# A change to a kernel

A Trainium2 kernel in Tile. Each change is traced through the code before it is run; then its result is given, and at the end why.

## The inputs

From the reference program:

~~~python
D_MODEL = 1024
BATCH = 1
SEQ = 2048
DEPTH = 1
CHUNK = 64
D_PLE = 256
BRANCH_W = 512
D_MIX = 3 * BRANCH_W
RWKV_HEADS = 8
RWKV_HEAD_DIM = BRANCH_W // RWKV_HEADS
DECAY_LORA = 64
ICLR_LORA = 64
RWKV_GN_EPS = 64e-5
S5_GROUP = 16
S5_GROUPS = BRANCH_W // S5_GROUP
S5_STATE = 64
LRU_BLOCKS = 8
LRU_BLOCK_DIM = BRANCH_W // LRU_BLOCKS
CONV_WIDTH = 4
LRU_C = 8.0
NORM_EPS = 1e-6
RWKV_SHIFT_W = 3 * BRANCH_W + DECAY_LORA + ICLR_LORA
SPLITS = [RWKV_SHIFT_W,
          RWKV_SHIFT_W + BRANCH_W,
          RWKV_SHIFT_W + 2 * BRANCH_W,
          RWKV_SHIFT_W + 3 * BRANCH_W,
          RWKV_SHIFT_W + 4 * BRANCH_W]
D_IN = RWKV_SHIFT_W + 5 * BRANCH_W
kernel_name = "hymba_rwkv7_s5_rglru_ple"
_first_inputs = setup_inputs
~~~

The reference program's inputs, by name, type and shape:

~~~text
x: float32 [1, 2048, 1024]
p: float32 [1, 1, 2048, 256]
norm_g: float32 [1, 1024]
w_in: float32 [1, 1024, 4224]
rwkv_mu: float32 [1, 1664]
rwkv_w0: float32 [1, 512]
rwkv_w2: float32 [1, 64, 512]
rwkv_a0: float32 [1, 512]
rwkv_a2: float32 [1, 64, 512]
rwkv_k_k: float32 [1, 512]
rwkv_k_a: float32 [1, 512]
rwkv_r_k: float32 [1, 8, 64]
rwkv_ln_w: float32 [1, 512]
rwkv_ln_b: float32 [1, 512]
s5_a_re: float32 [1, 32, 64]
s5_a_im: float32 [1, 32, 64]
s5_log_dt: float32 [1, 32]
s5_b_re: float32 [1, 32, 64, 16]
s5_b_im: float32 [1, 32, 64, 16]
s5_c_re: float32 [1, 32, 16, 64]
s5_c_im: float32 [1, 32, 16, 64]
s5_d: float32 [1, 512]
s5_glu_w: float32 [1, 512, 512]
s5_glu_b: float32 [1, 512]
lru_conv_w: float32 [1, 4, 512]
lru_conv_b: float32 [1, 512]
lru_wa: float32 [1, 8, 64, 64]
lru_ba: float32 [1, 512]
lru_wx: float32 [1, 8, 64, 64]
lru_bx: float32 [1, 512]
lru_lambda: float32 [1, 512]
w_out: float32 [1, 1536, 1024]
ple_w: float32 [1, 256, 1024]
ple_norm_g: float32 [1, 1024]
ple_gate_w: float32 [1, 1024, 1024]
final_norm_g: float32 [1024]
~~~

## The kernel

This version passes the check below. Parts that the changes do not touch are left out, as marked.

~~~python
import itertools
import math
from contextlib import ExitStack
import concourse.bass as bass
import concourse.tile as tile
from concourse import mybir
from concourse.masks import make_identity
from concourse._compat import with_exitstack
F32 = mybir.dt.float32
F32R = mybir.dt.float32r
I32 = mybir.dt.int32
AF = mybir.ActivationFunctionType
ALU = mybir.AluOpType
PSUM = bass.MemoryType.PSUM
DRAM = bass.MemoryType.DRAM
P = 128
D = 1024
W = 512
HALF = 1024
TB = 512
C = 64
NCH = TB // C
KD = D // P
CT = W // P
T5 = 8
EPS = 1e-6
GN_EPS = 64e-5
DECAY = math.exp(-0.5)
TWO_PI = 2.0 * math.pi
MAGIC = 12582912.0
O_K, O_V, O_LORA = 512, 1024, 1536
O_GRW, O_U, O_GS5, O_X, O_GLRU = 1664, 2176, 2688, 3200, 3712
@with_exitstack
def hymba_layer(ctx: ExitStack, tc: tile.TileContext, x, p, norm_g, w_in,
# ... lines 35 to 39 left out
    V, A, G, T = nc.vector, nc.scalar, nc.gpsimd, nc.tensor
    SEQ = x.shape[1]
    NH = SEQ // HALF
    NBLK = HALF // TB
    NT = SEQ // P
    NC5 = SEQ // T5
    x2, out2, p2d = x[0], out[0], p[0, 0]
    dram = ctx.enter_context(tc.tile_pool(name="dram", bufs=1, space=DRAM))
    const = ctx.enter_context(tc.tile_pool(name="const", bufs=1))
    psum = ctx.enter_context(tc.tile_pool(name="psum", bufs=2, space=PSUM))
    Yd = dram.tile([NT, P, 8, P], F32, name="Yd")
    Ys = dram.tile([NT, P, 4, P], F32, name="Ys")
    Hd = dram.tile([SEQ, D], F32, name="Hd")
    Ud = dram.tile([W, T5, NC5], F32, name="Ud")
    Gd = dram.tile([CT, P, SEQ], F32, name="Gd")
    Zd = dram.tile([W, T5, NC5], F32, name="Zd")
    def pmm(bufs=3):
        return psum.tile([P, 512], F32, tag="mm", name="ps_mm", bufs=bufs)
    def pprep():
        return psum.tile([P, 512], F32, tag="prep", name="ps_prep", bufs=2)
    def plate():
        return psum.tile([P, 512], F32, tag="late", name="ps_late", bufs=1)
    def tt(out, a, b, op):
        V.tensor_tensor(out=out, in0=a, in1=b, op=op)
    def mul(out, a, b):
        tt(out, a, b, ALU.mult)
    def add(out, a, b):
        tt(out, a, b, ALU.add)
    def sub(out, a, b):
        tt(out, a, b, ALU.subtract)
    def ts(out, a, s1, op0, s2=None, op1=None):
        if op1 is None:
            V.tensor_scalar(out=out, in0=a, scalar1=s1, scalar2=None, op0=op0)
        else:
            V.tensor_scalar(out=out, in0=a, scalar1=s1, scalar2=s2, op0=op0, op1=op1)
    def stt(out, a, s, b, op0, op1):
        V.scalar_tensor_tensor(out=out, in0=a, scalar=s, in1=b, op0=op0, op1=op1)
    def act(out, in_, func, scale=1.0, bias=0.0):
        A.activation(out=out, in_=in_, func=func, scale=scale, bias=bias)
    def split(hi, lo, raw, src):
        nc.sync.dma_start(out=raw, in_=src)
        A.copy(out=hi, in_=raw)
        sub(lo, raw, hi.bitcast(F32))
    def rsqrt(pool, v, n, tag):
        y = pool.tile([P, n], F32, tag=tag + "y", name=tag + "y", bufs=2)
        G.tensor_tensor(out=y, in0=v, in1=mhalf.broadcast_to([P, n]), op=ALU.pow)
        return y
    ident = const.tile([P, P], F32, name="ident")
    make_identity(nc, ident)
    mhalf = const.tile([P, 1], F32, name="mhalf")
    G.memset(mhalf, -0.5)
    def select(t, pattern, cm, base, op, fill):
        G.affine_select(out=t, in_=t, pattern=pattern, compare_op=op, fill=fill, base=base, channel_multiplier=cm)
    blk = const.tile([P, P], F32, name="blk")
# ... lines 94 to 96 left out
    sel = const.tile([P, 2], F32, name="sel")
# ... lines 98 to 100 left out
    cmask = const.tile([P, TB], F32, name="cmask")
    G.memset(cmask, 1.0)
    G.memset(cmask.rearrange("p (c t) -> p c t", t=C)[:, :, 0:1], 0.0)
    cen = const.tile([P, 64], F32, name="cen")
    add(cen, ident[:, 0:64], ident[:, 64:128])
    ts(cen, cen, 1.0 / 64, ALU.subtract)
    gm = const.tile([P, P], F32, name="gm")
    G.memset(gm, 1.0)
    for r in range(2):
        for q, op in ((0, ALU.is_gt), (1, ALU.is_ge)):
            select(gm[64 * r:64 * r + 64, 64 * q:64 * q + 64], [[1, 64]], -1, 0, op, 0.0)
    xi0 = const.tile([P, 8, 32], F32, name="xi0")
    V.memset(xi0, 0.0)
    V.tensor_reduce(out=xi0[:, 0, 0:4], in_=ident.rearrange("p (j q) -> p q j", q=4), op=ALU.add, axis=mybir.AxisListType.X)
    for i in range(1, 8):
        V.tensor_copy(out=xi0[:, i, 4 * i:4 * i + 4], in_=xi0[:, 0, 0:4])
    rows = []
    with tc.tile_pool(name="setup", bufs=1) as sp:
        stage = sp.tile([P, P], F32, name="stage")
        V.memset(stage, 0.0)
        off = {}
        def row(name, ap, n):
            off[name] = (sum(r[1] for r in rows), n)
            rows.append((name, n))
            o = off[name][0]
            nc.sync.dma_start(out=stage[o:o + n, :], in_=ap)
# ... lines 127 to 135 left out
        T.transpose(out=pst[:, 0:P], in_=stage, identity=ident)
        pc = const.tile([P, P], F32, name="pc")
        V.tensor_copy(out=pc, in_=pst[:, 0:P])
    def col(name, i, n=1):
        o = off[name][0] + i
        return pc[:, o:o + n]
    dc = const.tile([P, 64], F32, name="dc")
# ... lines 143 to 150 left out
    with tc.tile_pool(name="spl", bufs=1) as sp:
        lam = col("lam", 0, 4)
        e = sp.tile([P, 4], F32, name="e")
        s = sp.tile([P, 4], F32, name="s")
        s2 = sp.tile([P, 4], F32, name="s2")
        pl = sp.tile([P, 4], F32, name="pl")
        act(e, lam, AF.Abs)
        act(e, e, AF.Exp, scale=-1.0)
        ts(s, e, 2.0, ALU.add)
        V.reciprocal(out=s, in_=s)
# ... lines 161 to 167 left out
        ts(e, lam, -1.0, ALU.mult, 0.0, ALU.max)
        stt(pl, pl, 2.0, e, ALU.mult, ALU.add)
        ts(dc[:, o_sp:o_sp + 4], pl, 8.0, ALU.mult)
        ts(dc[:, o_sm:o_sm + 4], pl, -8.0, ALU.mult)
    def dcol(o, i):
        return dc[:, o + i:o + i + 1]
    wla = const.tile([P, W], F32, name="wla")
    nc.sync.dma_start(out=wla[0:64], in_=rwkv_w2[0])
    nc.sync.dma_start(out=wla[64:128], in_=rwkv_a2[0])
    carry = const.tile([P, 13], F32, name="carry")
    V.memset(carry, 0.0)
    lru_tail = const.tile([P, 4, 3], F32, name="lru_tail")
    V.memset(lru_tail, 0.0)
    lru_h = const.tile([P, 4], F32, name="lru_h")
    V.memset(lru_h, 0.0)
    s_carry = const.tile([P, 4, 64], F32, name="s_carry")
    V.memset(s_carry, 0.0)
    rws, xws = ExitStack(), ExitStack()
    rf = rws.enter_context(tc.tile_pool(name="rf", bufs=1, side="right", reuse_waits="tile"))
    rz = rws.enter_context(tc.tile_pool(name="rz", bufs=1, side="right", reuse_waits="tile"))
    rv = rws.enter_context(tc.tile_pool(name="rv", bufs=1, side="right", reuse_waits="tile"))
    rw = rws.enter_context(tc.tile_pool(name="rw", bufs=1, side="right", reuse_waits="tile"))
    rl = rws.enter_context(tc.tile_pool(name="rl", bufs=1, side="right", reuse_waits="tile"))
    LATE = {"kkr", "gr", "tm", "kb", "uv", "p0", "dl", "bon", "g2", "tc", "pt", "sd"}
    def pool_of(tag):
        return rl if tag in LATE else rf if tag == "tf" else rw
    wpool = xws.enter_context(tc.tile_pool(name="wpool", bufs=2, side="left", reuse_waits="tile"))
    xpool = xws.enter_context(tc.tile_pool(name="xpool", bufs=1, side="left", reuse_waits="tile"))
    def ring(tag, bufs):
        return lambda name: pool_of(tag).tile([P, TB], F32, tag=tag, name=name, bufs=bufs)
    tmp_f, tmp_p, tmp_c = ring("tf", 8), ring("tp", 6), ring("tc", 3)
    def load_xn(half):
        xh, xl = {}, {}
        for blk_i in range(NBLK):
            t0 = half * HALF + blk_i * TB
            xt = {}
            ss = rw.tile([P, 8], F32, tag="xss", name="xss", bufs=2)
            for q in range(4):
                for n in range(2):
                    xt[q, n] = tmp_f("xt")
                    nc.sync.dma_start(out=xt[q, n], in_=x2[t0 + q * P:t0 + (q + 1) * P, n * 512:(n + 1) * 512])
                    junk = pmm()
                    A.activation(out=junk, in_=xt[q, n], func=AF.Square, accum_out=ss[:, 4 * n + q:4 * n + q + 1])
            sv = rw.tile([P, 4], F32, tag="xsv", name="xsv", bufs=2)
            add(sv, ss[:, 0:4], ss[:, 4:8])
            ts(sv, sv, 1.0 / D, ALU.mult, EPS, ALU.add)
            rs = rsqrt(rw, sv, 4, "xr")
            for q in range(4):
                for n in range(2):
                    ts(xt[q, n], xt[q, n], rs[:, q:q + 1], ALU.mult)
            for k in range(KD):
                ps = pmm()
                for q in range(4):
                    T.transpose(out=ps[:, q * P:(q + 1) * P], in_=xt[q, k // 4][:, (k % 4) * P:(k % 4 + 1) * P],
                                identity=ident)
                h = xpool.tile([P, TB], F32R, tag=f"xh{k}_{blk_i}", name="xh")
                l = xpool.tile([P, TB], F32R, tag=f"xl{k}_{blk_i}", name="xl")
                act(h, ps, AF.Copy, scale=col("norm_g", k))
                stt(l, ps, col("norm_g", k), h.bitcast(F32), ALU.mult, ALU.subtract)
                xh[k, blk_i], xl[k, blk_i] = h, l
        return xh, xl
    w_v = w_in[0].rearrange("(k p) n -> p k n", p=P)
    def load_w(c0):
        hi = wpool.tile([P, KD, P], F32R, tag="whi", name="whi", bufs=2)
        lo = wpool.tile([P, KD, P], F32R, tag="wlo", name="wlo", bufs=2)
        for j in range(2):
            raw = wpool.tile([P, KD // 2, P], F32, tag="raw", name="wraw", bufs=3)
            ks = slice(j * KD // 2, (j + 1) * KD // 2)
            split(hi[:, ks], lo[:, ks], raw, w_v[:, ks, c0:c0 + P])
        return hi, lo
    def inproj(xn, w, blk_i):
        xh, xl = xn
        hi, lo = w
        ps = pmm()
        for k in range(KD):
            T.matmul(out=ps, lhsT=hi[:, k], rhs=xh[k, blk_i], start=(k == 0), stop=False)
            T.matmul(out=ps, lhsT=lo[:, k], rhs=xh[k, blk_i], start=False, stop=False)
            T.matmul(out=ps, lhsT=hi[:, k], rhs=xl[k, blk_i], start=False, stop=(k == KD - 1))
        return ps
    def shift(dst, ps, i):
        act(dst, ps, AF.Copy, scale=dcol(o_mu1, i))
        stt(dst[:, 0:1], carry[:, i:i + 1], col("mu", i), dst[:, 0:1], ALU.mult, ALU.add)
        stt(dst[:, 1:TB], ps[:, 0:TB - 1], col("mu", i), dst[:, 1:TB], ALU.mult, ALU.add)
        V.tensor_copy(out=carry[:, i:i + 1], in_=ps[:, TB - 1:TB])
    def gate2(g, ps):
        act(g, ps, AF.Tanh, scale=0.5)
        stt(g, g, 1.0, ps, ALU.add, ALU.mult)
        return g
    def spill_y(y, dst, ct, t0):
        nc.sync.dma_start(out=dst[t0 // P:t0 // P + 4, :, ct, :].rearrange("a c t -> c a t"),
                          in_=y.rearrange("c (a t) -> c a t", t=P))
    def lora(xn):
        w = load_w(O_LORA)
        zl = rz.tile([P, HALF], F32, tag="zl", name="zl", bufs=1)
        for b in range(NBLK):
            z = zl[:, b * TB:(b + 1) * TB]
            shift(z, inproj(xn, w, b), 12)
            act(z[0:64], z[0:64], AF.Tanh)
        return zl
    def rwkv_prep(hp, half, b, z, zl):
        k, r, v = z
        t0 = b * TB
        def wt(tag, shape=None, bufs=1):
            if shape is None:
                return tmp_p(tag)
            return pool_of(tag).tile(shape, F32, tag=tag, name=tag, bufs=bufs)
        ch = lambda t: t.rearrange("p (c t) -> p c t", t=C)
        ps, psa = pprep(), pprep()
        T.matmul(out=ps, lhsT=wla[0:64, hp * P:(hp + 1) * P], rhs=zl[0:64, t0:t0 + TB], start=True, stop=True)
        T.matmul(out=psa, lhsT=wla[64:128, hp * P:(hp + 1) * P], rhs=zl[64:128, t0:t0 + TB], start=True, stop=True)
        s = wt("s")
        act(s, ps, AF.Tanh, scale=0.5, bias=dcol(o_w0, hp))
        ts(s, s, 1.0, ALU.add)
        psl = wt("psl")
        V.tensor_tensor_scan(out=psl, data0=cmask, data1=s, initial=0.0, op0=ALU.mult, op1=ALU.add)
        ep = wt("ep", [P, NCH, C + 1])
        einv = wt("einv")
        V.memset(ep[:, :, 0:1], 1.0)
        act(ep[:, :, 1:C + 1], ch(psl), AF.Exp, scale=-0.5 * DECAY)
        act(einv, psl, AF.Exp, scale=0.5 * DECAY)
        dl = wt("dl", [P, NCH], 2)
        V.tensor_copy(out=dl, in_=ep[:, :, C])
        ta = wt("ta")
        act(ta, psa, AF.Tanh, scale=0.5, bias=dcol(o_a0, hp))
        kk = wt("kk")
        act(kk, k, AF.Copy, scale=col("k_k", hp))
        sq = wt("sq")
        act(sq, kk, AF.Square)
        psn = pprep()
        T.matmul(out=psn[0:2], lhsT=sel, rhs=sq, start=True, stop=True)
        nrow = wt("nrow")
        A.copy(out=nrow[0:2], in_=psn[0:2])
        nd = dram.tile([2, 2, NCH, 32], F32, tag="nd", name="nd", bufs=2)
        for bl in range(2):
            nc.sync.dma_start(out=nd[:, bl], in_=nrow[0:2].rearrange("h (c b t) -> h b c t", b=2, t=32)[:, bl])
        inv = wt("inv", [P, 32], 2)
        nc.sync.dma_start(out=inv, in_=nd.rearrange("h b c t -> (h b c) t").unsqueeze(1).broadcast_to([32, 4, 32]))
        ts(inv, inv, 1e-24, ALU.max)
        V.reciprocal(out=inv, in_=inv)
        kkr = wt("kkr", [P, NCH, 2, C], 2)
        mul(kkr[:, :, 0], ch(kk), ep[:, :, 0:C])
        mul(kkr[:, :, 1], ch(r), ep[:, :, 1:C + 1])
        km = wt("km")
        ts(km, ta, dcol(o_ka2, hp), ALU.mult, dcol(o_ka1, hp), ALU.add)
        mul(km, km, k)
        b2 = wt("b2")
        stt(b2, ta, 1.0, kk, ALU.add, ALU.mult)
        bk = wt("bk", [P, NCH, 2, C])
        for h in range(2):
            hs = slice(64 * h, 64 * h + 64)
            stt(bk[hs, :, h], ch(b2)[hs], 0.5, ch(einv)[hs], ALU.mult, ALU.mult)
            mul(bk[hs, :, 1 - h], ch(km)[hs], ch(einv)[hs])
        stt(r, r, col("r_k", hp), km, ALU.mult, ALU.mult)
        psq = pprep()
        T.matmul(out=psq, lhsT=blk, rhs=r, start=True, stop=True)
        bon = wt("bon", [P, TB], 2)
        mul(bon, psq, v)
        gk = wt("gk", [P, NCH, 2, C], 1)
        gr = wt("gr", [P, NCH, 2, C], 2)
        gd = wt("gd", [P, NCH, 32], 1)
        for dst, j in ((gk, 0), (gr, 1)):
            for h in range(2):
                hs = slice(64 * h, 64 * h + 64)
                ps = pprep()
                for c in range(NCH):
                    T.matmul(out=ps[:, c * C:(c + 1) * C], lhsT=bk[hs, c].rearrange("p a t -> p (a t)"),
                             rhs=kkr[hs, c, j], start=True, stop=True)
                for bl in range(2 if j == 0 else 0):
                    g = slice(64 * h + 32 * bl, 64 * h + 32 * bl + 32)
                    A.copy(out=gd[g], in_=ch(ps)[g, :, 32 * bl:32 * bl + 32])
                mul(dst[:, :, h], ch(ps), gm[:, j * C:(j + 1) * C].unsqueeze(1).broadcast_to([P, NCH, C]))
        kb = wt("kb", [P, NCH, P], 1)
        for q in range(2):
            ps = plate()
            for c in range(4):
                T.transpose(out=ps[:, c * P:(c + 1) * P], in_=bk[:, 4 * q + c].rearrange("p a t -> p (a t)"),
                            identity=ident)
            A.copy(out=kb[:, 4 * q:4 * q + 4], in_=ps.rearrange("p (c t) -> p c t", t=P))
        uv = wt("uv", [P, NCH, 2, C], 2)
        psv = plate()
        for c in range(NCH):
            for h in range(2):
                hs, os = slice(64 * h, 64 * h + 64), slice(64 * (1 - h), 64 * (1 - h) + 64)
                T.matmul(out=psv[os, c * C:(c + 1) * C], lhsT=v[hs, c * C:(c + 1) * C], rhs=cen[hs],
                         start=True, stop=True, tile_position=(64 * h, 64 * (1 - h)))
        for h in range(2):
            os = slice(64 * (1 - h), 64 * (1 - h) + 64)
            A.copy(out=uv[os, :, h], in_=ch(psv)[os])
        psp = plate()
        for c in range(NCH):
            for h in range(2):
                o = 64 * (1 - h)
                T.matmul(out=psp[64 * h:64 * h + 64, c * C:(c + 1) * C], lhsT=gk[o:o + 64, c, h],
                         rhs=uv[o:o + 64, c, h], start=True, stop=True, tile_position=(o, 64 * h))
        p0 = wt("p0", [P, NCH, C], 1)
        A.copy(out=p0, in_=ch(psp))
        ms = wt("ms", [P, 32, 32])
        V.transpose(out=ms.rearrange("p s t -> p t s"),
                    in_=gd.rearrange("p c t -> p t c").unsqueeze(3).broadcast_to([P, 32, NCH, 4]))
        xs = wt("xs", [P, 8, 32])
        mul(xs, xi0, inv.unsqueeze(1).broadcast_to([P, 8, 32]))
        for o, n in ((0, 16), (16, 15)):
            mul(ms[:, o:o + n, o + 1:32], ms[:, o:o + n, o + 1:32], inv[:, o + 1:32].unsqueeze(1).broadcast_to([P, n, 31 - o]))
        for st in range(31):
            ni, n = st // 4 + 1, 31 - st
            tmp = wt("stmp", [P, 8, 32], 2)
            mul(tmp[:, 0:ni, 0:n], xs[:, 0:ni, st:st + 1].broadcast_to([P, ni, n]),
                ms[:, st:st + 1, st + 1:32].broadcast_to([P, ni, n]))
            sub(xs[:, 0:ni, st + 1:32], xs[:, 0:ni, st + 1:32], tmp[:, 0:ni, 0:n])
        tn = wt("stmp", [P, 8, 32], 2).rearrange("p i (c q) -> p i c q", q=4)
        V.transpose(out=tn.rearrange("p i c q -> p i (c q)"), in_=xs)
        tm = wt("tm", [P, NCH, C], 1)
        for h in range(2):
            V.memset(tm[64 * h + 32:64 * h + 64, :, 0:32], 0.0)
            for bl in range(2):
                g = slice(64 * h + 32 * bl, 64 * h + 32 * bl + 32)
                V.transpose(out=tm[g, :, 32 * bl:32 * bl + 32], in_=tn[g].rearrange("p i c q -> p c i q"))
        psc = plate()
        for c in range(NCH):
            for h in range(2):
                o = 64 * h
                T.matmul(out=psc[o + 32:o + 64, 32 * c:32 * c + 32], lhsT=gk[o:o + 32, c, h, 32:64],
                         rhs=tn[o:o + 32, :, c], start=True, stop=True, tile_position=(o, o + 32))
        qn = wt("stmp", [P, 8, 32], 2)
        for h in range(2):
            hs = slice(64 * h + 32, 64 * h + 64)
            A.copy(out=qn[hs], in_=psc[hs, 0:256].rearrange("p (c t) -> p c t", t=32))
        psd = plate()
        for c in range(NCH):
            for h in range(2):
                o = 64 * h
                T.matmul(out=psd[o:o + 32, 32 * c:32 * c + 32], lhsT=qn[o + 32:o + 64, c],
                         rhs=tm[o + 32:o + 64, c, 32:64], start=True, stop=True, tile_position=(o + 32, o))
        for h in range(2):
            hs = slice(64 * h, 64 * h + 32)
            act(tm[hs, :, 32:64], psd[hs, 0:256].rearrange("p (c t) -> p c t", t=32), AF.Copy, scale=-1.0)
        return kkr, gr, tm, kb, uv, p0, dl, bon
    def rwkv_chain(hp, half, b, q_, g2):
        kkr, gr, tm, kb, uv, p0, dl, bon = q_
        def wt(tag, shape=None, bufs=1):
            if shape is None:
                return tmp_c(tag)
            return pool_of(tag).tile(shape, F32, tag=tag, name=tag, bufs=bufs)
        sa = tmp_c("sa").rearrange("p (a b) -> p a b", b=C)
        V.tensor_copy(out=sa[:, 0], in_=s_carry[:, hp])
        for c in range(NCH):
            ps = psum.tile([P, 512], F32, tag="chain", name="ps_chain", bufs=1)
            for h in range(2):
                hs = slice(64 * h, 64 * h + 64)
                T.matmul(out=ps[hs, 0:64], lhsT=kkr[hs, c, 0], rhs=sa[hs, c], start=True, stop=True,
                         tile_position=(64 * h, 64 * h))
            pt = wt("pt", [P, C], 2)
            add(pt, ps[:, 0:64], p0[:, c])
            for h in range(2):
                hs = slice(64 * h, 64 * h + 64)
                T.matmul(out=ps[hs, 64:128], lhsT=tm[hs, c], rhs=pt[hs], start=True, stop=True,
                         tile_position=(64 * h, 64 * h))
            for h in range(2):
                hs = slice(64 * h, 64 * h + 64)
                ts(uv[hs, c, h], ps[hs, 64:128], -1.0, ALU.mult)
            sd = wt("sd", [P, C], 2)
            act(sd, sa[:, c], AF.Copy, scale=dl[:, c:c + 1])
            for h in range(2):
                hs = slice(64 * h, 64 * h + 64)
                T.matmul(out=ps[hs, 128:192], lhsT=kb[:, c, 64 * h:64 * h + 64], rhs=uv[:, c, h], start=True, stop=True,
                         tile_position=(0, 64 * h))
            dst = sa[:, c + 1] if c + 1 < NCH else s_carry[:, hp]
            stt(dst, ps[:, 128:192], dl[:, c:c + 1], sd, ALU.mult, ALU.add)
        psy = psum.tile([P, 512], F32, tag="y", name="ps_y", bufs=1)
        for c in range(NCH):
            for h in range(2):
                hs = slice(64 * h, 64 * h + 64)
                T.matmul(out=psy[hs, c * C:(c + 1) * C], lhsT=sa[hs, c], rhs=kkr[hs, c, 1], start=(c == 0), stop=False,
                         tile_position=(64 * h, 64 * h), skip_group_check=True)
        for c in range(NCH):
            for h in range(2):
                hs = slice(64 * h, 64 * h + 64)
                T.matmul(out=psy[hs, c * C:(c + 1) * C], lhsT=uv[:, c, h], rhs=gr[:, c, h], start=False,
                         stop=True, tile_position=(0, 64 * h), skip_group_check=True)
        rst = wt("rst")
        act(rst, psy, AF.Square)
        psr = plate()
        T.matmul(out=psr, lhsT=blk, rhs=rst, start=True, stop=True)
        rst = wt("rst")
        act(rst, psr, AF.Ln, scale=1.0 / 64, bias=gneps)
        act(rst, rst, AF.Exp, scale=-0.5)
        mul(rst, psy, rst)
        stt(rst, rst, col("ln_w", hp), bon, ALU.mult, ALU.add)
        stt(rst, rst, col("ln_b", hp), g2, ALU.add, ALU.mult)
        spill_y(rst, Yd, hp, half * HALF + b * TB)
    gneps = const.tile([P, 1], F32, name="gneps")
    V.memset(gneps, GN_EPS)
    def rwkv_in(hp, xn):
        zs = [[], []]
        for nm, o, i in (("k", O_K, 4 + hp), ("r", 0, hp), ("v", O_V, 8 + hp)):
            w = load_w(o + hp * P)
            for b in range(NBLK):
                z = (rv if nm == "v" else rz).tile([P, TB], F32, tag="z" + nm, name="z" + nm, bufs=ZB[nm])
                shift(z, inproj(xn, w, b), i)
                zs[b].append(z)
        return zs
    def rwkv_gate(hp, xn):
        w = load_w(O_GRW + hp * P)
        return [gate2(rl.tile([P, TB], F32, tag="g2", name="g2", bufs=2), inproj(xn, w, b)) for b in range(NBLK)]
    ZB = {"k": 2, "r": 2, "v": 3}
    def lru(ct, half, xn):
        def wt(tag, shape=None, bufs=1):
            if shape is None:
                return tmp_f(tag)
            return pool_of(tag).tile(shape, F32, tag=tag, name=tag, bufs=bufs)
        w = load_w(O_X + ct * P)
        wg = load_w(O_GLRU + ct * P)
        wab = rz.tile([P, 2, P], F32, tag="wab", name="wab", bufs=1)
        V.memset(wab, 0.0)
        for q, src in ((0, lru_wa), (1, lru_wx)):
            for b in range(2):
                nc.sync.dma_start(out=wab[64 * b:64 * b + 64, q, 64 * b:64 * b + 64], in_=src[0, 2 * ct + b])
        for b in range(NBLK):
            ps = inproj(xn, w, b)
            xc = wt("xc")
            act(xc, ps, AF.Identity, scale=col("conv_w", 12 + ct), bias=col("conv_b", ct))
            for j in range(3):
                n = 3 - j
                cw = col("conv_w", 4 * j + ct)
                stt(xc[:, n:TB], ps[:, 0:TB - n], cw, xc[:, n:TB], ALU.mult, ALU.add)
                stt(xc[:, 0:n], lru_tail[:, ct, j:3], cw, xc[:, 0:n], ALU.mult, ALU.add)
            V.tensor_copy(out=lru_tail[:, ct], in_=ps[:, TB - 3:TB])
            g2 = gate2(tmp_f("g2"), inproj(xn, wg, b))
            psr, psi = pmm(), pmm()
            T.matmul(out=psr, lhsT=wab[:, 0], rhs=xc, start=True, stop=True)
            T.matmul(out=psi, lhsT=wab[:, 1], rhs=xc, start=True, stop=True)
            r_ = wt("lr")
            act(r_, psr, AF.Sigmoid, bias=col("ba", ct))
            ti = wt("li")
            act(ti, psi, AF.Tanh, scale=0.5, bias=dcol(o_bx, ct))
            th = wt("lth")
            act(th, r_, AF.Tanh, scale=dcol(o_sp, ct))
            a = wt("la")
            act(a, r_, AF.Exp, scale=dcol(o_sm, ct))
            act(r_, a, AF.Square)
            stt(th, r_, 1.0, th, ALU.add, ALU.mult)
            act(th, th, AF.Sqrt, scale=0.25)
            stt(ti, ti, 1.0, xc, ALU.add, ALU.mult)
            mul(ti, ti, th)
            h = wt("lh")
            V.tensor_tensor_scan(out=h, data0=a, data1=ti, initial=lru_h[:, ct:ct + 1], op0=ALU.mult, op1=ALU.add)
            V.tensor_copy(out=lru_h[:, ct:ct + 1], in_=h[:, TB - 1:TB])
            mul(h, h, g2)
            spill_y(h, Yd, 4 + ct, half * HALF + b * TB)
    def s5_in(ct, half, xn):
        w = load_w(O_U + ct * P)
        wg = load_w(O_GS5 + ct * P)
        for b in range(NBLK):
            t0 = half * HALF + b * TB
            ps = inproj(xn, w, b)
            us = tmp_f("us").rearrange("p (j c) -> p j c", j=T5)
            A.copy(out=us, in_=ps.rearrange("p (c j) -> p j c", j=T5))
            nc.sync.dma_start(out=Ud[ct * P:(ct + 1) * P, :, t0 // T5:(t0 + TB) // T5], in_=us)
            psg = inproj(xn, wg, b)
            g2 = gate2(tmp_f("g2"), psg)
            nc.sync.dma_start(out=Gd[ct, :, t0:t0 + TB], in_=g2)
    def fill(i, half, xn):
        f, j = ((lru, 0), (lru, 2), (s5_in, 0), (s5_in, 2))[i // 2]
        f(j + i % 2, half, xn)
    for half in range(NH):
        xn = load_xn(half)
        zl = lora(xn)
        zs = rwkv_in(0, xn)
        for hp in range(4):
            pre = rwkv_prep(hp, half, 0, zs[0], zl)
            fill(2 * hp, half, xn)
            g2 = rwkv_gate(hp, xn)
            rwkv_chain(hp, half, 0, pre, g2[0])
            pre = rwkv_prep(hp, half, 1, zs[1], zl)
            if hp < 3:
                zs = rwkv_in(hp + 1, xn)
            fill(2 * hp + 1, half, xn)
            rwkv_chain(hp, half, 1, pre, g2[1])
    xws.close()
    rws.close()
    def split_rows(pool, src, rows_, nm, stage):
        hs_, ls_ = [], []
        for k in rows_:
            l = pool.tile([P, D], F32R, name=f"{nm}l{k}")
            h = pool.tile([P, D], F32R, name=f"{nm}h{k}")
            split(h, l, stage(), src[k * P:(k + 1) * P])
            hs_.append(h)
            ls_.append(l)
        return hs_, ls_
    def mm3(ps, a_h, a_l, b_h, b_l, n):
        nk = len(b_h)
        ns = slice(n * 512, (n + 1) * 512)
        for k in range(nk):
            T.matmul(out=ps, lhsT=a_h[:, k], rhs=b_h[k][:, ns], start=(k == 0), stop=False)
            T.matmul(out=ps, lhsT=a_l[:, k], rhs=b_h[k][:, ns], start=False, stop=False)
            T.matmul(out=ps, lhsT=a_h[:, k], rhs=b_l[k][:, ns], start=False, stop=(k == nk - 1))
    def split_y(pool, src, i, n, scale):
        yr = hq.tile([P, n, P], F32, tag="ht", name="yr", bufs=3)
        nc.sync.dma_start(out=yr, in_=src[i])
        yl = pool.tile([P, n, P], F32R, tag="yl", name="yl", bufs=2)
        yh = pool.tile([P, n, P], F32R, tag="yh", name="yh", bufs=2)
        act(yh, yr, AF.Copy, scale=scale)
        stt(yl, yr, scale, yh.bitcast(F32), ALU.mult, ALU.subtract)
        return yh, yl
    s5c, ow = ExitStack(), ExitStack()
    sc = s5c.enter_context(tc.tile_pool(name="s5c", bufs=1, side="left", reuse_waits="tile"))
    wp = ow.enter_context(tc.tile_pool(name="wp", bufs=1, side="left", reuse_waits="tile"))
    hq = ctx.enter_context(tc.tile_pool(name="hq", bufs=1, side="right", reuse_waits="tile"))
    wq = ctx.enter_context(tc.tile_pool(name="wq", bufs=1, side="right", reuse_waits="tile"))
    gwp = ctx.enter_context(tc.tile_pool(name="gwp", bufs=1, side="right", reuse_waits="tile"))
    def stage_q():
        return hq.tile([P, D], F32, tag="ht", name="st", bufs=3)
    woh, wol = split_rows(wp, w_out[0], (0, 1, 2, 3, 8, 9, 10, 11), "wo", stage_q)
    def o1a(i):
        ht = hq.tile([P, D], F32, tag="ht", name="ht", bufs=3)
        nc.sync.dma_start(out=ht, in_=x2[i * P:(i + 1) * P])
        yh, yl = split_y(wq, Yd, i, 8, 0.5)
        for n in range(2):
            ps = pmm()
            mm3(ps, yh, yl, woh, wol, n)
            add(ht[:, n * 512:(n + 1) * 512], ps, ht[:, n * 512:(n + 1) * 512])
        nc.sync.dma_start(out=Hd[i * P:(i + 1) * P], in_=ht)
    glw = []
    for j in range(2):
        l = gwp.tile([P, 2, W], F32R, tag="g4", name="gll", bufs=4)
        h = gwp.tile([P, 2, W], F32R, tag="g4", name="glh", bufs=4)
# ... lines 594 to 596 left out
    def o1a_next(n):
        for _ in range(n):
            i = next(todo, None)
            if i is not None:
                o1a(i)
    NG = 32
    ar = sc.tile([P, NG], F32, name="ar")
    ai = sc.tile([P, NG], F32, name="ai")
    al = sc.tile([P, NG], F32, name="al")
    thp = sc.tile([P, NG], F32, name="thp")
    rho = sc.tile([P, NG], F32, name="rho")
    fr = sc.tile([P, NG], F32, name="fr")
    wr = sc.tile([P, NG], F32, name="wr")
    wi = sc.tile([P, NG], F32, name="wi")
    pr = sc.tile([P, 9, NG], F32, name="pr")
    pi = sc.tile([P, 9, NG], F32, name="pi")
    prd = sc.tile([P, T5, NG], F32, name="prd")
    pid = sc.tile([P, T5, NG], F32, name="pid")
    tmps = [sc.tile([P, NG], F32, name=f"stm{i}") for i in range(8)]
    t0_, t1_, t2_, t3_, t4_, t5_, t6_, t7_ = tmps
    st32 = sc.tile([NG, 2, P], F32, name="st32")
# ... lines 618 to 620 left out
    ps = pprep()
    T.transpose(out=ps[:, 0:NG], in_=st32[:, 0], identity=ident[0:NG, 0:NG])
    T.transpose(out=ps[:, NG:2 * NG], in_=st32[:, 1], identity=ident[0:NG, 0:NG])
    V.tensor_copy(out=ar, in_=ps[:, 0:NG])
    V.tensor_copy(out=ai, in_=ps[:, NG:2 * NG])
    nc.sync.dma_start(out=t0_, in_=s5_log_dt.broadcast_to([P, NG]))
    act(t0_, t0_, AF.Exp)
    mul(al, ar, t0_)
    mul(thp, ai, t0_)
    act(t1_, al, AF.Tanh, scale=0.5)
    ts(t2_, t1_, -1.0, ALU.mult, 1.0, ALU.add)
    V.reciprocal(out=t2_, in_=t2_)
    stt(t1_, t1_, 2.0, t2_, ALU.mult, ALU.mult)
    ts(t2_, thp, 1.0 / TWO_PI, ALU.mult, MAGIC, ALU.add)
    ts(t2_, t2_, MAGIC, ALU.subtract)
    for cst in (6.28125, 0.0019353071693331003, TWO_PI - 6.28125 - 0.0019353071693331003):
        stt(thp, t2_, -cst, thp, ALU.mult, ALU.add)
    ts(thp, thp, 3.1415925, ALU.min, -3.1415925, ALU.max)
    act(t3_, thp, AF.Sin)
    act(t4_, thp, AF.Sin, scale=0.5)
    mul(t4_, t4_, t4_)
    ts(t5_, t4_, -2.0, ALU.mult, 1.0, ALU.add)
# ... lines 643 to 650 left out
    mul(t7_, t1_, t5_)
    stt(t7_, t4_, -2.0, t7_, ALU.mult, ALU.add)
    mul(t2_, ar, ar)
    mul(t0_, ai, ai)
    add(t2_, t2_, t0_)
    V.reciprocal(out=t2_, in_=t2_)
# ... lines 657 to 675 left out
        V.tensor_copy(out=prd[:, b], in_=pr[:, 7 - b])
        V.tensor_copy(out=pid[:, b], in_=pi[:, 7 - b])
    ip = sc.tile([P, 2 * P + 16], F32, name="ip")
    V.tensor_copy(out=ip[:, 0:P], in_=ident)
    V.tensor_copy(out=ip[:, P:P + 64], in_=ident[:, 64:128])
    ts(ip[:, P + 64:2 * P], ident[:, 0:64], -1.0, ALU.mult)
    dm = sc.tile([P, 16], F32, name="dm")
    V.tensor_copy(out=dm, in_=ident[:, 112:128])
    ramp = sc.tile([P, NC5], F32, name="ramp")
    G.iota(ramp, pattern=[[1, NC5]], base=1, channel_multiplier=0, allow_small_or_imprecise_dtypes=True)
    db = sc.tile([P, W], F32, name="db")
    nc.sync.dma_start(out=db, in_=s5_d.broadcast_to([P, W]))
    bb1 = sc.tile([P, NG, 16], F32, name="bb1")
    bb2 = sc.tile([P, NG, 16], F32, name="bb2")
    q1 = sc.tile([P, CT, P], F32, name="q1")
    q2 = sc.tile([P, CT, P], F32, name="q2")
    s5t = ExitStack()
    st_ = s5t.enter_context(tc.tile_pool(name="s5t", bufs=1, side="right", reuse_waits="tile"))
    b1 = st_.tile([P, NG, 16], F32, name="b1")
    b2 = st_.tile([P, NG, 16], F32, name="b2")
    bre, bim = (a[0].rearrange("g p h -> p g h") for a in (s5_b_re, s5_b_im))
    for dst, a, b in ((b1, bre, bim), (b2, bim, bre)):
# ... lines 698 to 700 left out
    def bc(t):
        return t.unsqueeze(2).broadcast_to([P, NG, 16])
    bt = st_.tile([P, NG, 16], F32, name="bt")
# ... lines 704 to 709 left out
    cst_ = st_.tile([P, CT, 3, 64], F32, name="cst_")
# ... lines 711 to 714 left out
    V.tensor_copy(out=cst_[:, :, 2], in_=cst_[:, :, 0])
    for j, dst in ((0, q1), (1, q2)):
        ps = pprep()
# ... lines 718 to 720 left out
        V.tensor_copy(out=dst, in_=ps.rearrange("p (a b) -> p a b", b=P))
# ... lines 722 to 725 left out
    sw = s5s.enter_context(tc.tile_pool(name="s5w", bufs=1, side="right", reuse_waits="tile"))
    S4 = [P, 8, 16, T5]
    def s5_batch(ct):
        gs = slice(8 * ct, 8 * ct + 8)
        def wt(tag, shape, bufs=1):
            return sw.tile(shape, F32, tag=tag, name=tag, bufs=bufs)
# ... lines 732 to 740 left out
        def pw(a):
            return a[:, :, gs].rearrange("p m g -> p g m").unsqueeze(3).broadcast_to(zt)
# ... lines 743 to 774 left out
        A.copy(out=tb, in_=tj.rearrange("p j g h -> p g h j"))
        for q4 in range(2):
# ... lines 777 to 785 left out
            for g2 in (2 * q4, 2 * q4 + 1):
                zs = wt("zs", [P, 2, NC5], 2)
                psy = psum.tile([P, 2, 256], F32, tag=("late", "chain", "y")[g2 % 3], name="ps_s5y", bufs=1)
# ... lines 789 to 819 left out
    fa = ctx.enter_context(tc.tile_pool(name="fa", bufs=1, side="right", reuse_waits="tile"))
    glu = ExitStack()
    gp = glu.enter_context(tc.tile_pool(name="glu", bufs=1, side="right", reuse_waits="tile"))
    for b in range(SEQ // TB):
        zg, zh, zl = [], [], []
        for ct in range(CT):
            z = gp.tile([P, T5, TB // T5], F32, tag=f"zg{ct}", name="zg", bufs=1)
            nc.sync.dma_start(out=z, in_=Zd[ct * P:(ct + 1) * P, :, b * TB // T5:(b + 1) * TB // T5])
            zv = z.rearrange("p j c -> p c j")
            h = gp.tile([P, TB], F32R, tag=f"zh{ct}", name="zh", bufs=1)
            l = gp.tile([P, TB], F32R, tag=f"zl{ct}", name="zl", bufs=1)
# ... lines 831 to 835 left out
        for ct in range(CT):
# ... lines 837 to 843 left out
            g2 = gp.tile([P, TB], F32, tag="g2", name="g2s", bufs=2)
            nc.sync.dma_start(out=g2, in_=Gd[ct, :, b * TB:(b + 1) * TB])
            tq = gp.tile([P, TB], F32, tag="tq", name="tq", bufs=1)
# ... lines 847 to 852 left out
        if b == 0:
            wsh, wsl = split_rows(fa, w_out[0], range(4, 8), "ws", lambda: fa.tile([P, D], F32, tag="st", name="st", bufs=1))
# ... lines 855 to 857 left out
    fw = ctx.enter_context(tc.tile_pool(name="fw", bufs=1, side="left", reuse_waits="tile"))
    fp = ctx.enter_context(tc.tile_pool(name="fp", bufs=1, side="right", reuse_waits="tile"))
    stages = itertools.cycle([(fa, "st"), (fp, "hr")])
    def stage_f():
        pool, tag = next(stages)
        return pool.tile([P, D], F32, tag=tag, name="st", bufs=1)
    pwh, pwl = split_rows(fw, ple_w[0], range(2), "pw", stage_f)
    gwh, gwl = split_rows(fw, ple_gate_w[0], range(KD), "pg", stage_f)
    png = fp.tile([P, D], F32, name="png")
    nc.sync.dma_start(out=png, in_=ple_norm_g.broadcast_to([P, D]))
    fng = fp.tile([P, D], F32, name="fng")
    nc.sync.dma_start(out=fng, in_=final_norm_g.unsqueeze(0).broadcast_to([P, D]))
    def stage_a(i):
        pt = fa.tile([P, 256], F32, tag="pt", name="pt", bufs=1)
        nc.sync.dma_start(out=pt, in_=p2d[i * P:(i + 1) * P])
        ps = pprep()
        for k in range(2):
            T.transpose(out=ps[:, k * P:(k + 1) * P], in_=pt[:, k * P:(k + 1) * P], identity=ident)
        ph = fa.tile([P, 2, P], F32R, tag="ph", name="ph", bufs=2)
        pl = fa.tile([P, 2, P], F32R, tag="pl", name="pl", bufs=2)
        psx = ps[:, 0:256].rearrange("p (k t) -> p k t", t=P)
        A.copy(out=ph, in_=psx)
        sub(pl, psx, ph.bitcast(F32))
        hr = hq.tile([P, D], F32, tag="ht", name="hr", bufs=3) if i % 3 < 2 else fp.tile([P, D], F32, tag="hr", name="hr", bufs=1)
# ... lines 882 to 888 left out
    def stage_b(i, ph, pl, hr):
        hh = fp.tile([P, KD, P], F32R, tag="hh", name="hh", bufs=2)
        hl = fp.tile([P, KD, P], F32R, tag="hl", name="hl", bufs=2)
# ... lines 892 to 899 left out
        e = gwp.tile([P, D], F32, tag="g4", name="e", bufs=4)
        se = fp.tile([P, 2], F32, tag="se", name="se", bufs=2)
        for n in range(2):
# ... lines 903 to 906 left out
            junk = fp.tile([P, 512], F32, tag="junk", name="fj", bufs=1)
            A.activation(out=junk, in_=e[:, ns], func=AF.Square, accum_out=se[:, n:n + 1])
        s1 = fp.tile([P, 1], F32, tag="s1", name="s1", bufs=2)
# ... lines 910 to 913 left out
        tg = gwp.tile([P, D], F32, tag="g4", name="ftg", bufs=4)
# ... lines 915 to 921 left out
        s2 = fp.tile([P, 1], F32, tag="s2", name="s2", bufs=2)
        A.activation(out=tg, in_=e, func=AF.Square, accum_out=s2)
        ts(s2, s2, 1.0 / D, ALU.mult, EPS, ALU.add)
        rf = rsqrt(fp, s2, 1, "rf")
# ... lines 926 to 932 left out
_INS = ["x", "p", "norm_g", "w_in",
# ... lines 934 to 937 left out
def kernel(**inputs):
# ... lines 939 to 943 left out
    for name in _INS:
        a = np.ascontiguousarray(inputs[name])
        arrays[f"in_{name}"] = a
        args.append(nc.dram_tensor(f"in_{name}", a.shape, mybir.dt.from_np(a.dtype), kind="ExternalInput").ap())
    o = nc.dram_tensor("out_0", inputs["x"].shape, F32, kind="ExternalOutput").ap()
# ... lines 949 to 953 left out
~~~

## The check

Each version is built for the chip and then run in the instruction-level simulator with its race detector on. The run must end, and the outputs must be finite and agree with the reference within bounds. A version can fail by a data race, a semaphore race, a deadlock, NaN or inf, wrong values, a read of memory that it has not written, or a refusal by the build. The simulator fills memory that was never written with NaN and refuses most reads of bytes that still belong to an earlier tile. Tile gives a tile its slot at its first write; tiles of one tag take their slots in the order in which the code first writes them, while other ready work may be reordered; a deadlock over slots is found when the kernel is built.

## Change 1, to the kernel above

~~~diff
--- before.py
+++ after.py
@@ -188,14 +188,14 @@
     rv = rws.enter_context(tc.tile_pool(name="rv", bufs=1, side="right", reuse_waits="tile"))
     rw = rws.enter_context(tc.tile_pool(name="rw", bufs=1, side="right", reuse_waits="tile"))
     rl = rws.enter_context(tc.tile_pool(name="rl", bufs=1, side="right", reuse_waits="tile"))
-    LATE = {"kkr", "gr", "tm", "kb", "uv", "p0", "dl", "bon", "g2", "tc", "pt", "sd"}
+    LATE = {"kx", "gr", "tm", "kb", "uv", "p0", "dl", "bon", "g2", "tc", "pt", "sd"}
     def pool_of(tag):
         return rl if tag in LATE else rf if tag == "tf" else rw
     wpool = xws.enter_context(tc.tile_pool(name="wpool", bufs=2, side="left", reuse_waits="tile"))
     xpool = xws.enter_context(tc.tile_pool(name="xpool", bufs=1, side="left", reuse_waits="tile"))
     def ring(tag, bufs):
         return lambda name: pool_of(tag).tile([P, TB], F32, tag=tag, name=name, bufs=bufs)
-    tmp_f, tmp_p, tmp_c = ring("tf", 8), ring("tp", 6), ring("tc", 3)
+    tmp_f, tmp_p, tmp_c = ring("tf", 7), ring("tp", 6), ring("tc", 2)
     def load_xn(half):
         xh, xl = {}, {}
         for blk_i in range(NBLK):
@@ -304,9 +304,11 @@
         nc.sync.dma_start(out=inv, in_=nd.rearrange("h b c t -> (h b c) t").unsqueeze(1).broadcast_to([32, 4, 32]))
         ts(inv, inv, 1e-24, ALU.max)
         V.reciprocal(out=inv, in_=inv)
-        kkr = wt("kkr", [P, NCH, 2, C], 2)
-        mul(kkr[:, :, 0], ch(kk), ep[:, :, 0:C])
-        mul(kkr[:, :, 1], ch(r), ep[:, :, 1:C + 1])
+        kx = wt("kx", [P, NCH, 3, C], 2)
+        mul(kx[:, :, 2], ch(r), ep[:, :, 1:C + 1])
+        for h in range(2):
+            hs = slice(64 * h, 64 * h + 64)
+            mul(kx[hs, :, h], ch(kk)[hs], ep[hs, :, 0:C])
         km = wt("km")
         ts(km, ta, dcol(o_ka2, hp), ALU.mult, dcol(o_ka1, hp), ALU.add)
         mul(km, km, k)
@@ -322,21 +324,26 @@
         T.matmul(out=psq, lhsT=blk, rhs=r, start=True, stop=True)
         bon = wt("bon", [P, TB], 2)
         mul(bon, psq, v)
-        gk = wt("gk", [P, NCH, 2, C], 1)
         gr = wt("gr", [P, NCH, 2, C], 2)
         gd = wt("gd", [P, NCH, 32], 1)
-        for dst, j in ((gk, 0), (gr, 1)):
+        go = wt("go", [P, NCH, 32], 1)
+        for j in range(2):
             for h in range(2):
-                hs = slice(64 * h, 64 * h + 64)
+                hs, os = slice(64 * h, 64 * h + 64), slice(64 * (1 - h), 64 * (1 - h) + 64)
                 ps = pprep()
                 for c in range(NCH):
                     T.matmul(out=ps[:, c * C:(c + 1) * C], lhsT=bk[hs, c].rearrange("p a t -> p (a t)"),
-                             rhs=kkr[hs, c, j], start=True, stop=True)
-                for bl in range(2 if j == 0 else 0):
-                    g = slice(64 * h + 32 * bl, 64 * h + 32 * bl + 32)
-                    A.copy(out=gd[g], in_=ch(ps)[g, :, 32 * bl:32 * bl + 32])
-                mul(dst[:, :, h], ch(ps), gm[:, j * C:(j + 1) * C].unsqueeze(1).broadcast_to([P, NCH, C]))
-        kb = wt("kb", [P, NCH, P], 1)
+                             rhs=kx[hs, c, 2 if j else h], start=True, stop=True)
+                if j == 0:
+                    for bl in range(2):
+                        g = slice(64 * h + 32 * bl, 64 * h + 32 * bl + 32)
+                        A.copy(out=gd[g], in_=ch(ps)[g, :, 32 * bl:32 * bl + 32])
+                    g = slice(64 * h, 64 * h + 32)
+                    A.copy(out=go[g], in_=ch(ps)[g, :, 32:64])
+                    mul(kx[os, :, h], ch(ps)[os], gm[os, 0:C].unsqueeze(1).broadcast_to([64, NCH, C]))
+                else:
+                    mul(gr[:, :, h], ch(ps), gm[:, C:2 * C].unsqueeze(1).broadcast_to([P, NCH, C]))
+        kb = wt("kb", [P, NCH, P], 2)
         for q in range(2):
             ps = plate()
             for c in range(4):
@@ -353,14 +360,6 @@
         for h in range(2):
             os = slice(64 * (1 - h), 64 * (1 - h) + 64)
             A.copy(out=uv[os, :, h], in_=ch(psv)[os])
-        psp = plate()
-        for c in range(NCH):
-            for h in range(2):
-                o = 64 * (1 - h)
-                T.matmul(out=psp[64 * h:64 * h + 64, c * C:(c + 1) * C], lhsT=gk[o:o + 64, c, h],
-                         rhs=uv[o:o + 64, c, h], start=True, stop=True, tile_position=(o, 64 * h))
-        p0 = wt("p0", [P, NCH, C], 1)
-        A.copy(out=p0, in_=ch(psp))
         ms = wt("ms", [P, 32, 32])
         V.transpose(out=ms.rearrange("p s t -> p t s"),
                     in_=gd.rearrange("p c t -> p t c").unsqueeze(3).broadcast_to([P, 32, NCH, 4]))
@@ -376,7 +375,7 @@
             sub(xs[:, 0:ni, st + 1:32], xs[:, 0:ni, st + 1:32], tmp[:, 0:ni, 0:n])
         tn = wt("stmp", [P, 8, 32], 2).rearrange("p i (c q) -> p i c q", q=4)
         V.transpose(out=tn.rearrange("p i c q -> p i (c q)"), in_=xs)
-        tm = wt("tm", [P, NCH, C], 1)
+        tm = wt("tm", [P, NCH, C], 2)
         for h in range(2):
             V.memset(tm[64 * h + 32:64 * h + 64, :, 0:32], 0.0)
             for bl in range(2):
@@ -386,7 +385,7 @@
         for c in range(NCH):
             for h in range(2):
                 o = 64 * h
-                T.matmul(out=psc[o + 32:o + 64, 32 * c:32 * c + 32], lhsT=gk[o:o + 32, c, h, 32:64],
+                T.matmul(out=psc[o + 32:o + 64, 32 * c:32 * c + 32], lhsT=go[o:o + 32, c],
                          rhs=tn[o:o + 32, :, c], start=True, stop=True, tile_position=(o, o + 32))
         qn = wt("stmp", [P, 8, 32], 2)
         for h in range(2):
@@ -401,49 +400,47 @@
         for h in range(2):
             hs = slice(64 * h, 64 * h + 32)
             act(tm[hs, :, 32:64], psd[hs, 0:256].rearrange("p (c t) -> p c t", t=32), AF.Copy, scale=-1.0)
-        return kkr, gr, tm, kb, uv, p0, dl, bon
+        return kx, gr, tm, kb, uv, dl, bon
     def rwkv_chain(hp, half, b, q_, g2):
-        kkr, gr, tm, kb, uv, p0, dl, bon = q_
+        kx, gr, tm, kb, uv, dl, bon = q_
+        heads = [slice(0, 64), slice(64, 128)]
         def wt(tag, shape=None, bufs=1):
             if shape is None:
                 return tmp_c(tag)
             return pool_of(tag).tile(shape, F32, tag=tag, name=tag, bufs=bufs)
-        sa = tmp_c("sa").rearrange("p (a b) -> p a b", b=C)
-        V.tensor_copy(out=sa[:, 0], in_=s_carry[:, hp])
+        for h, hs in enumerate(heads):
+            V.tensor_copy(out=uv[hs, 0, h], in_=s_carry[hs, hp])
+        psy = psum.tile([P, 512], F32, tag="y", name="ps_y", bufs=1)
         for c in range(NCH):
+            yc = slice(c * C, (c + 1) * C)
             ps = psum.tile([P, 512], F32, tag="chain", name="ps_chain", bufs=1)
-            for h in range(2):
-                hs = slice(64 * h, 64 * h + 64)
-                T.matmul(out=ps[hs, 0:64], lhsT=kkr[hs, c, 0], rhs=sa[hs, c], start=True, stop=True,
-                         tile_position=(64 * h, 64 * h))
+            for h, hs in enumerate(heads):
+                T.matmul(out=ps[hs, 0:64], lhsT=kx[:, c, h], rhs=uv[:, c, h], start=True, stop=True,
+                         tile_position=(0, 64 * h))
+            for h, hs in enumerate(heads):
+                T.matmul(out=psy[hs, yc], lhsT=uv[hs, c, h], rhs=kx[hs, c, 2], start=(c == 0), stop=False,
+                         tile_position=(64 * h, 64 * h), skip_group_check=True)
+            sd = wt("sd", [P, C], 2)
+            for h, hs in enumerate(heads):
+                act(sd[hs], uv[hs, c, h], AF.Copy, scale=dl[hs, c:c + 1])
             pt = wt("pt", [P, C], 2)
-            add(pt, ps[:, 0:64], p0[:, c])
-            for h in range(2):
-                hs = slice(64 * h, 64 * h + 64)
+            V.tensor_copy(out=pt, in_=ps[:, 0:64])
+            for h, hs in enumerate(heads):
                 T.matmul(out=ps[hs, 64:128], lhsT=tm[hs, c], rhs=pt[hs], start=True, stop=True,
                          tile_position=(64 * h, 64 * h))
-            for h in range(2):
-                hs = slice(64 * h, 64 * h + 64)
+            for h, hs in enumerate(heads):
                 ts(uv[hs, c, h], ps[hs, 64:128], -1.0, ALU.mult)
-            sd = wt("sd", [P, C], 2)
-            act(sd, sa[:, c], AF.Copy, scale=dl[:, c:c + 1])
-            for h in range(2):
-                hs = slice(64 * h, 64 * h + 64)
-                T.matmul(out=ps[hs, 128:192], lhsT=kb[:, c, 64 * h:64 * h + 64], rhs=uv[:, c, h], start=True, stop=True,
+            for h, hs in enumerate(heads):
+                T.matmul(out=ps[hs, 128:192], lhsT=kb[:, c, hs], rhs=uv[:, c, h], start=True, stop=True,
                          tile_position=(0, 64 * h))
-            dst = sa[:, c + 1] if c + 1 < NCH else s_carry[:, hp]
-            stt(dst, ps[:, 128:192], dl[:, c:c + 1], sd, ALU.mult, ALU.add)
-        psy = psum.tile([P, 512], F32, tag="y", name="ps_y", bufs=1)
-        for c in range(NCH):
-            for h in range(2):
-                hs = slice(64 * h, 64 * h + 64)
-                T.matmul(out=psy[hs, c * C:(c + 1) * C], lhsT=sa[hs, c], rhs=kkr[hs, c, 1], start=(c == 0), stop=False,
-                         tile_position=(64 * h, 64 * h), skip_group_check=True)
-        for c in range(NCH):
-            for h in range(2):
-                hs = slice(64 * h, 64 * h + 64)
-                T.matmul(out=psy[hs, c * C:(c + 1) * C], lhsT=uv[:, c, h], rhs=gr[:, c, h], start=False,
-                         stop=True, tile_position=(0, 64 * h), skip_group_check=True)
+            if c + 1 < NCH:
+                for h, hs in enumerate(heads):
+                    stt(uv[hs, c + 1, h], ps[hs, 128:192], dl[hs, c:c + 1], sd[hs], ALU.mult, ALU.add)
+            else:
+                stt(s_carry[:, hp], ps[:, 128:192], dl[:, c:c + 1], sd, ALU.mult, ALU.add)
+            for h, hs in enumerate(heads):
+                T.matmul(out=psy[hs, yc], lhsT=uv[:, c, h], rhs=gr[:, c, h], start=False, stop=True,
+                         tile_position=(0, 64 * h), skip_group_check=True)
         rst = wt("rst")
         act(rst, psy, AF.Square)
         psr = plate()
@@ -469,7 +466,7 @@
     def rwkv_gate(hp, xn):
         w = load_w(O_GRW + hp * P)
         return [gate2(rl.tile([P, TB], F32, tag="g2", name="g2", bufs=2), inproj(xn, w, b)) for b in range(NBLK)]
-    ZB = {"k": 2, "r": 2, "v": 3}
+    ZB = {"k": 2, "r": 2, "v": 2}
     def lru(ct, half, xn):
         def wt(tag, shape=None, bufs=1):
             if shape is None:
@@ -509,7 +506,7 @@
             act(th, th, AF.Sqrt, scale=0.25)
             stt(ti, ti, 1.0, xc, ALU.add, ALU.mult)
             mul(ti, ti, th)
-            h = wt("lh")
+            h = r_
             V.tensor_tensor_scan(out=h, data0=a, data1=ti, initial=lru_h[:, ct:ct + 1], op0=ALU.mult, op1=ALU.add)
             V.tensor_copy(out=lru_h[:, ct:ct + 1], in_=h[:, TB - 1:TB])
             mul(h, h, g2)
~~~

### Trace

1. Hunks in diff order.
 - Pools: `LATE` renames "kkr" to "kx". `ring("tf", 8)` becomes 7, and `ring("tc", 3)` becomes 2.
 - `rwkv_prep`, first part: `kx` [P, 8, 3, 64], two buffers, replaces `kkr` [P, 8, 2, 64]. Index 2 holds r, and index h holds kk on the rows of head h.
 - `rwkv_prep`, Gram loop: `gk` goes. `go` [P, 8, 32] comes. The masked block goes into `kx[os, :, h]`. `kb` goes from 1 to 2 buffers.
 - `psp`/`p0` go. `tm` goes to 2 buffers. `psc` reads `go`.
 - `rwkv_chain`: the state lives in `uv[hs, c, h]` instead of `sa`. The `psy` matmuls move into the chunk loop.
 - `ZB["v"]` goes from 3 to 2.
 - `lru`: `h = r_` replaces a ring tile.

2. Space, per partition on the right-side pools. `kx`: 8·3·64·4 = 6144 B, twice, against 4096 B twice, so +4096. `kb` +4096, `tm` +2048, `go` +1024. Against these: `gk` −4096, `p0` −2048, `tc` −2048, `tf` −2048, `zv` −2048. The sum is +11264 − 12288 = −1024 B. The total shrinks, so space does not refuse the build.

3. Ring "tf" in `load_xn`, which the diff does not edit. Does any user hold more than seven tiles at once? The lines are `for q in range(4): for n in range(2): xt[q, n] = tmp_f("xt")`, then a DMA into it, then `A.activation(out=junk, in_=xt[q, n], func=AF.Square, accum_out=ss[:, 4 * n + q:4 * n + q + 1])`. `tmp_f` takes `tag="tf"` from `rf` whatever name is passed, so all eight draw on one ring.
 First trips, half 0, blk_i 0: xt[0,0] takes slot 0, xt[0,1] slot 1, xt[1,0] slot 2, xt[1,1] slot 3, xt[2,0] slot 4, xt[2,1] slot 5, xt[3,0] slot 6. The last trip, xt[3,1], is the eighth tile, and its first write is the DMA. It needs a released slot, and no other tag shares this ring.

4. Can any of the first seven be released before that DMA? A tile is released after all its accessors. For xt[0,0] these are the DMA, the Square, `ts(xt[q, n], xt[q, n], rs[:, q:q + 1], ALU.mult)` and the transposes `in_=xt[q, k // 4][...]` for k = 0..3. The `ts` needs `rs`. That is `rsqrt(rw, sv, 4, "xr")`, one GpSimd instruction over all four columns of `sv`. `sv` comes from `add(sv, ss[:, 0:4], ss[:, 4:8])`, which reads all eight columns of `ss`.
 Column 4·1 + 3 = 7 is written only by the Square of xt[3,1], the tile still without a slot. The chain is: slot for xt[3,1] → release of some earlier xt → its `ts` and transposes → `rs` → `sv` → `ss[:, 7:8]` → Square of xt[3,1] → DMA into xt[3,1] → slot. Each of the seven earlier tiles has the same `ts` dependence, so none breaks the cycle.

5. Could reordering open it? The edges are true data dependences plus the slot limit. No order makes `sv` ready without column 7, and the eight tiles are first written in code order. With eight slots the first block just fitted, and the count of eight was exactly this loop's need. The cycle appears at the first half and first block, before any changed compute line matters.

6. Remaining places: `kx`. For h = 0, `mul(kx[hs, :, h], ...)` writes rows 0–63 of index 0. The matmul reads `kx[hs, c, 2 if j else h]` on those rows, and the masked product goes to `kx[os, :, h]`, rows 64–127 of index 0. For h = 1 the halves swap in index 1. All 128 rows of indices 0 and 1 are thus written before the chain reads `kx[:, c, h]`. The old `psp` used `gk[o:o + 64, c, h]` with o = 64(1−h), which are the same rows, so the merged K = 128 matmul yields the old sum of state term plus `p0`.

7. `go`: `A.copy(out=go[g], in_=ch(ps)[g, :, 32:64])` with g = 64h..64h+31. The old operand `gk[o:o + 32, c, h, 32:64]` was masked by `gm`, which keeps column > row. Columns 32–63 all exceed rows 0–31, so the unmasked copy is equal. `psc` reads only those rows.

8. Chain state. `V.tensor_copy(out=uv[hs, 0, h], in_=s_carry[hs, hp])` fills chunk 0, and `stt(uv[hs, c + 1, h], ...)` fills chunks 1..7. At c = 7 the `else` writes `s_carry`. Is the state overwritten too early by `ts(uv[hs, c, h], ps[hs, 64:128], -1.0, ALU.mult)`? Its readers, the first matmul, the `psy` state matmul and the `sd` activation, are all coded before it, and Tile tracks write-after-read on the tile. The `kb` and `gr` matmuls are coded after it and see u, as they should.

9. `psy` bits. At c = 0 each head's matmul has `start=True`. The Trainium skill's PSUM page says this clears the whole bank on the quadrants written, here two per head. The `gr` matmul then adds onto columns 0–63. At c = 1 the columns 64–127 still have clear bits, so the state matmul overwrites and `gr` adds, and likewise to c = 7. The two heads write different quadrants.

10. Smaller rings. `rwkv_chain` now takes only two `tc` tiles, both `rst`, so two slots serve. `lru` holds xc, g2, lr, li, lth and la, six of seven. `h = r_` is safe because `stt(th, r_, 1.0, th, ...)` is the last reader of r_ before the scan. With `v` at 2 buffers, the next head's z for block 0 waits on the last reads of v in an earlier `rwkv_prep`, which are coded before `rwkv_in(hp + 1, xn)`. The block 1 prep also precedes it.

11. Forecast. The rewritten recurrence holds up algebraically and in its buffers. The decisive fault is the "tf" ring of seven under eight tiles that must all be live until `rs` exists. It binds on every schedule and arises in the first block, so the build is expected to report a slot deadlock before anything is simulated.

Verdict before the run: it deadlocks (chance of passing: 3 in 100).

### Result

The version deadlocked.

~~~text
DeadlockException: Deadlock detected!
Tile ep_1451 (needed by I-1453, InstMemset from kernel.py::285) is waiting for a slot of tag 'ep' (without tag= or offset=, a tile's tag is its name) of pool 'rw' (bufs=1); all of that tag's slots are held by ep_739.
Tile wab_1953 (needed by I-1954, InstMemset from kernel.py::478) is waiting for a slot of tag 'wab' (without tag= or offset=, a tile's tag is its name) of pool 'rz' (bufs=1); all of that tag's slots are held by wab_1031.
Tile tm_2533 (needed by I-2534, InstMemset from kernel.py::380) is waiting for a slot of tag 'tm' (without tag= or offset=, a tile's tag is its name) of pool 'rl' (bufs=2); all of that tag's slots are held by tm_1677, tm_965.
Tile xt_242 (needed by I-243, InstDMACopy from kernel.py::208) is waiting for a slot of tag 'tf' of pool 'rf' (bufs=7); all of that tag's slots are held by xt_214, xt_218, xt_222, xt_226, xt_230, xt_234, xt_238.
Tile whi_590 (needed by I-594, InstTensorCopy from kernel.py::81) is waiting for a slot of tag 'whi' (without tag= or offset=, a tile's tag is its name) of pool 'wpool' (bufs=2); all of that tag's slots are held by whi_449, whi_520.
Tile wraw_666 (needed by I-667, InstDMACopy from kernel.py::80) is waiting for a slot of tag 'raw' of pool 'wpool' (bufs=3); all of that tag's slots are held by wraw_592, wraw_596, wraw_662.
If the tiles on a line above must be live at the same time, raise bufs= for their tag or give some of them another tag.
  line 946, in kernel: with tile.TileContext(nc) as tc:
~~~

## Trying a fix

Steps 3 and 4 found it: xt_242, the DMA at line 208, is the eighth tile on tag 'tf' (bufs=7); xt_214 to xt_238 hold every slot. The repair needs an eighth live tile. Restoring 2048 B would exceed the original total by 1024 B, so the idle "tp" ring supplies it.

~~~diff
--- before.py
+++ after.py
@@ -205,5 +205,5 @@
             for q in range(4):
                 for n in range(2):
-                    xt[q, n] = tmp_f("xt")
+                    xt[q, n] = (tmp_p if q + n == 4 else tmp_f)("xt")
                     nc.sync.dma_start(out=xt[q, n], in_=x2[t0 + q * P:t0 + (q + 1) * P, n * 512:(n + 1) * 512])
                     junk = pmm()
~~~

Only q = 3, n = 1 gives q + n = 4, so seven tiles use "tf" and one uses "tp", whose six slots otherwise serve rwkv_prep. Both rings hold [P, TB] F32 tiles, so the space total does not change. The "tp" tile waits only on tiles earlier in the code, and its transposes release it before the next prep. The remaining risk is a fault in the rewritten chain that the deadlock hid; steps 6 to 9 hold. Chance of passing: 88 in 100.

The patched version passed the check.

The pass confirms that seven "tf" slots and one "tp" slot carry the eight tiles, and that the rest of the change holds in the simulator; the patched version was not run on a chip. The patch cures the fault and keeps the change. The eighth tile now shares slots with `rwkv_prep`. An eighth "tf" slot is another place to mend, at 2048 B that no run tested.

## Why change 1 failed

The rule that decides the case is that a tile gets its slot at its first write, and a full tag gives none until one of its tiles has had its last use. The check's description and the message supply it; the dependence chain comes from the code. Before the change, `ring("tf", 8)` matched the eight tiles of `load_xn` exactly.

On a chip. The build stops while the instructions are being ordered, so no program exists and nothing reaches a chip.

The trace in hindsight. Steps 3 and 4 decided it, and they hold. The recounts agree: growth of 4096 + 4096 + 2048 + 1024 = 11264 B against savings of 12288 B, and six ring tiles in `lru`. The patched version keeps the rest of the change, so its pass supports steps 6 to 10 on `kx`, `go`, the chain state, the `psy` flags and the smaller `tc` and `v` rings, as far as the check reaches. The run showed no second fault behind the first.

To carry over. When a change lowers `bufs` of a shared tag, count for every user of the ring, unedited functions included, the tiles that must be live before the first can be released. Here the one `add` into `sv`, which reads the `ss` columns of all eight tiles, fixed that count at eight.
